# A change to a kernel

A Trainium2 kernel in raw Bass. Each change is traced through the code before it is run; then its result is given, and at the end why.

## The inputs

From the reference program:

~~~python
D_MODEL = 1024
BATCH = 1
SEQ = 128
DEPTH = 1
DEC_BATCH = 1
DEC_SEQ = 1024
PAST_LEN = 128
GRID_W = 64
GLA_HEADS = 4
GLA_KEY = D_MODEL // 2
GLA_VAL = D_MODEL
GLA_DK = GLA_KEY // GLA_HEADS
GLA_DV = GLA_VAL // GLA_HEADS
GATE_RANK = 16
GLA_TAU = 16.0
GLA_CHUNK = 64
S5_WIDTH = D_MODEL
S5_GROUP = 16
S5_GROUPS = S5_WIDTH // S5_GROUP
S5_STATE = 64
S5_CHUNK = 128
LRU_WIDTH = 3 * D_MODEL // 2
LRU_BLOCK = 128
LRU_BLOCKS = LRU_WIDTH // LRU_BLOCK
LRU_CONV = 4
LRU_C = 8.0
MLP_HIDDEN = 4 * D_MODEL
ALPHA = (2.0 * DEPTH) ** 0.25
BETA = (8.0 * DEPTH) ** -0.25
IN_WIDTHS = (GLA_KEY, GLA_KEY, GLA_VAL, GLA_VAL, 2 * GATE_RANK, S5_WIDTH, LRU_WIDTH, LRU_WIDTH, 3 * D_MODEL)
IN_COLS = sum(IN_WIDTHS)
kernel_name = "hybrid_gla_s5_rglru_flow_step"
F32 = jnp.float32
~~~

The reference program's inputs, by name, type and shape:

~~~text
x_prompt: float32 [1, 128, 1024]
x_sample: float32 [1, 1024, 1024]
state_gla: float32 [1, 1, 2, 4, 128, 256]
state_s5_re: float32 [1, 1, 2, 64, 64]
state_s5_im: float32 [1, 1, 2, 64, 64]
state_lru: float32 [1, 1, 2, 1536]
c: float32 [1, 1024]
c_ctx: float32 [1024]
w_ada: float32 [1, 1024, 6144]
b_ada: float32 [1, 6144]
w_in: float32 [1, 1024, 10272]
gla_w_gate: float32 [1, 2, 16, 512]
gla_b_gate: float32 [1, 2, 512]
gla_norm_g: float32 [1, 1024]
s5_lam_re: float32 [1, 2, 64, 64]
s5_lam_im: float32 [1, 2, 64, 64]
s5_log_step: float32 [1, 2, 64]
s5_b_re: float32 [1, 64, 64, 16]
s5_b_im: float32 [1, 64, 64, 16]
s5_c_re: float32 [1, 64, 16, 64]
s5_c_im: float32 [1, 64, 16, 64]
s5_d: float32 [1, 1024]
s5_w_glu: float32 [1, 1024, 1024]
lru_conv_w: float32 [1, 4, 1536]
lru_conv_b: float32 [1, 1536]
lru_w_a: float32 [1, 2, 12, 128, 128]
lru_b_a: float32 [1, 2, 1536]
lru_w_i: float32 [1, 2, 12, 128, 128]
lru_b_i: float32 [1, 2, 1536]
lru_lam: float32 [1, 2, 1536]
w_br_gla: float32 [1, 1024, 1024]
w_br_s5: float32 [1, 1024, 1024]
w_br_lru: float32 [1, 1536, 1024]
w_out: float32 [1, 1024, 1024]
ln1_g: float32 [1, 1024]
ln1_b: float32 [1, 1024]
ln2_g: float32 [1, 1024]
ln2_b: float32 [1, 1024]
w_mlp_in: float32 [1, 1024, 4096]
w_mlp_out: float32 [1, 4096, 1024]
~~~

## The kernel

This version passes the check below. Parts that the changes do not touch are left out, as marked.

~~~python
from contextlib import ExitStack
import numpy as np
import concourse.bass as bass
from concourse import mybir
F32 = mybir.dt.float32
F32R = mybir.dt.float32r
I32 = mybir.dt.int32
ALU = mybir.AluOpType
ACT = mybir.ActivationFunctionType
P = 128
D = 1024
KD = D // P
TC = 128
TS = 1024
T = TC + TS
NB = 3
# ... lines 17 to 21 left out
HEADS = 4
DK = 128
# ... lines 24 to 26 left out
GCH = 64
# ... lines 28 to 38 left out
GROUPS = 64
S5P = 64
S5I = 16
SCH = 8
NCH = T // SCH
# ... lines 44 to 48 left out
UW = 1024
PROJ0 = 7
AHEAD = 3
# ... lines 52 to 57 stand in the diff
(PC_W, PC_B, PC_BA, PC_BI, PC_C, PC_H0, PC_NEG, PC_NEG2) = (0, 4, 5, 7, 9, 11, 13, 15)
NPC = 17
class Chain:
    def __init__(self, eng, sem, i=0, per=0):
        self.eng, self.sem, self.base, self.per, self.n = eng, sem, i * per, per, 0
    def mark(self, ins):
        ins.then_inc(self.sem, 1)
        self.n += 1
    def sync(self):
        self.eng.wait_ge(self.sem, self.base + self.n)
    def __call__(self, ins):
        self.mark(ins)
        self.sync()
    def end(self):
        assert self.n == self.per, (self.n, self.per)
def move(dve, out, in_):
    return dve.tensor_scalar(out, in_, 1.0, None, ALU.mult)
def grid_table(pos_r, pos_c, k):
    if k < KD // 2:
        return pos_r[:, k, :].unsqueeze(2).to_broadcast([P, ROWS, GRID_W])
    return pos_c[:, k - KD // 2, :].unsqueeze(1).to_broadcast([P, ROWS, GRID_W])
def rev(ap):
# ... lines 80 to 95 stand in the diff
        self.zero = ctx.enter_context(nc.sbuf_tensor("zero", [P, 1], F32))[:, 0:1]
        self.psum = ctx.enter_context(nc.psum_tensor("bank", [P, 8 * 512], F32))
        self.bank = [self.psum[:, i * 512:(i + 1) * 512] for i in range(8)]
        self.stage, self.sems = 1, []
    def weight_buffers(self, ctx):
        self.raw, self.hi, self.lo = ([ctx.enter_context(self.nc.sbuf_tensor(f"w{self.stage}_{part}{s}", [P, UW], dt)) for s in range(2)]
                                      for part, dt in (("raw", F32), ("hi", F32R), ("lo", F32R)))
    def sem(self, name):
        self.sems.append(self.nc.alloc_semaphore(name=f"stage{self.stage}_{name}"))
        return self.sems[-1]
# ... lines 106 to 109 left out
def low_parts(pool, lo, raw, hi):
    for x in range(0, UW, UW // 4):
        part = slice(x, x + UW // 4)
        ins = pool.tensor_tensor(lo[:, part], raw[:, part], hi[:, part].bitcast(F32), ALU.subtract)
    return ins
class Stream:
    def __init__(self, core, name):
        self.core = core
        self.raw, self.hi, self.lo = [r[:] for r in core.raw], core.hi, core.lo
        self.raw_in = [core.sem(f"{name}_raw_in{s}") for s in range(2)]
        self.hi_done = core.sem(f"{name}_hi_done")
        self.split_done = core.sem(f"{name}_split_done")
        self.proj_done = core.sem(f"{name}_proj_done")
        self.bank_free = [core.sem(f"{name}_bank_free{s}") for s in range(2)]
# ... lines 124 to 131 left out
    def split(self, pool, u, par, q, groups_before, width=UW, used=None):
# ... lines 133 to 141 left out
        pool.tensor_tensor(self.lo[par][:, w], self.raw[par][:, w], self.hi[par][:, w].bitcast(F32),
                           ALU.subtract).then_inc(self.split_done, 1)
# ... lines 144 to 148 left out
    def split_lo(self, pool, u, par):
        pool.wait_ge(self.hi_done, u + 1)
        low_parts(pool, self.lo[par], self.raw[par], self.hi[par]).then_inc(self.split_done, 1)
    def project(self, pe, u, par, q, rhi, rlo, set_=None, nk=KD, k0=0, wait_split=True, start=True, stop=True,
# ... lines 153 to 156 left out
        for b in range(NB):
            if start:
                sem, base = free or (self.bank_free[set_], 3 * q)
                pe.wait_ge(sem, base + b + 1)
# ... lines 161 to 168 left out
def modulate_and_lru(core, hhi, hlo, mod, lctx, gctx):
    nc, dram = core.nc, core.dram
    with ExitStack() as ctx:
        ctx.callback(core.end_stage)
        def sb(name, shape, dt=F32):
            return ctx.enter_context(nc.sbuf_tensor(name, shape, dt))
        def sem(name):
            return core.sem(name)
        NSR, NSC = 4, 5
        S = Stream(core, "lru")
        with ExitStack() as early:
            def tmp_sb(name, shape):
                return early.enter_context(nc.sbuf_tensor(name, shape, F32))
            x = tmp_sb("x", [P, KD, T])
            pos_r = tmp_sb("pos_r", [P, KD // 2, ROWS])
            pos_c = tmp_sb("pos_c", [P, KD // 2, GRID_W])
            crow = tmp_sb("crow", [P, 2, D])
            prod = tmp_sb("prod", [P, D])
            dot = tmp_sb("dot", [P, NROW, 2])
# ... lines 188 to 195 stand in the diff
        xc_hi = sb("xc_hi", [P, T], F32R)
        xc_lo = sb("xc_lo", [P, T], F32R)
        rt = [sb(f"rt{d}", [P, T]) for d in range(2)]
# ... lines 199 to 237 left out
        with nc.Block() as block:
            @block.sync
            def _(sync):
# ... lines 241 to 300 left out
                for i in range(LBLK):
# ... lines 302 to 306 left out
                    if i == 2:
                        sync.dma_start(pre.wgate[0:64], dram["gla_wgate"]).then_inc(gla_small, 16)
                        sync.dma_start(pre.params[:], dram["gla_params"]).then_inc(gla_small, 16)
# ... lines 310 to 409 left out
            def _(act):
# ... lines 411 to 459 left out
                def decays(i):
# ... lines 461 to 463 left out
                    for d in range(2):
                        act.activation(at[d][:], rt[d][:], ACT.Exp, scale=params[:, i, PC_NEG + d:PC_NEG + d + 1])
                        act.activation(ht[d][:], rt[d][:], ACT.Exp,
                                       scale=params[:, i, PC_NEG2 + d:PC_NEG2 + d + 1]).then_inc(act_s, 1)
                    for d in range(2):
                        act.wait_ge(act_s, 2 * i + d + 1)
                        act.activation(rt[d][:], rt[d][:], ACT.Tanh,
                                       scale=params[:, i, PC_C + d:PC_C + d + 1]).then_inc(tanh_done, 1)
# ... lines 472 to 487 left out
                lam = params[:, :, PC_C:PC_C + 2]
# ... lines 489 to 538 left out
                for b in range(NB):
                    act.wait_ge(gla_mm, NB + b + 1)
                    act.activation(pre.q[:, b * BW:(b + 1) * BW], core.bank[AHEAD_BANK[NB + b]][:, 0:BW], ACT.Copy,
                                   scale=DK ** -0.5).then_inc(q_done, 1)
# ... lines 543 to 545 left out
            def _(dve):
                st = Chain(dve, dve_s)
                def coefficients():
                    dve.wait_ge(z_done, 2)
                    lam = params[:, :, PC_C:PC_C + 2]
# ... lines 551 to 577 left out
                def low_part(i):
                    dve.wait_ge(xh_done, i + 1)
                    dve.tensor_tensor(xc_lo[:, 0:TC], xc[i % 2][:, 0:TC], xc_hi[:, 0:TC].bitcast(F32), ALU.subtract)
                    dve.tensor_tensor(xc_lo[:, TC:T], xc[i % 2][:, XCS:XCS + TS], xc_hi[:, TC:T].bitcast(F32),
                                      ALU.subtract).then_inc(xl_done, 1)
# ... lines 583 to 611 left out
                def modulation():
# ... lines 613 to 632 left out
                    for n in range(NB * KD + 1):
                        if n < NB * KD:
# ... lines 635 to 637 left out
                            lo, hi = b * BW, (b + 1) * BW
# ... lines 639 to 643 left out
                        if n:
# ... lines 645 to 647 left out
                            dve.tensor_tensor(hlo[:, k, cols], h[(n - 1) % 4][:], hhi[:, k, cols].bitcast(F32),
                                              ALU.subtract).then_inc(lo_done, 1)
# ... lines 650 to 670 left out
                dve.scalar_tensor_tensor(pre.qd[:], pre.qd[:], 0.0, pre.ki[:], ALU.min, ALU.subtract).then_inc(forgot, 1)
                dve.wait_ge(forgot, 1)
                st(dve.tensor_tensor_scan(pre.ki[:], pre.run[:], pre.qd[:], 0.0, ALU.mult, ALU.add))
                half = pre.ki[:].rearrange("p (n x) -> p n x", x=P)[:, :, 0:GCH]
# ... lines 675 to 682 stand in the diff
        def sb(name, shape, dt=F32):
            return ctx.enter_context(nc.sbuf_tensor(name, shape, dt))
        def sem(name):
            return core.sem(name)
# ... lines 687 to 692 stand in the diff
        ki = [pre.ki, sb("ki1", [P, T])]
        mids = [pre.mids, sb("mids1", [P, NPAIR])]
        first = [sb(f"first{d}", [P, NPAIR]) for d in range(2)]
# ... lines 696 to 711 left out
        scale = sb("gla_scale", [P, BW])
        eps = sb("gla_eps", [P, 1])
        rr = [sb(f"rr{s}", [P, BW]) for s in range(2)]
        (small_in, state_in, band_mm, band_free, item_mm, free_act, free_dve, act_s, dve_s, ln_done, cum_done, ec_done, ke_done,
         k_free, gated, sc_mm, st_done, o_mm, o_done, sq_done, vs_done, rs_done, gm_done, rm_done, final_done, const_done) = (
            sem(n) for n in (
# ... lines 718 to 724 stand in the diff
        STEPS = [(0, n) for n in range(NPAIR)] + [(1, 0)] + [(1, n) for n in range(NPAIR - 1, 0, -1)]
        PIECES = ((0, 1, 2), (0, 2, 1))
        LAST = HEADS - 1
        FREED_AT = {n: s for s, (d, n) in enumerate(STEPS) if d}
        VALUES = [list(range(NPAIR))] + [[0, 8, 7, 6, 5, 4, 1, 2, 3]] * LAST
# ... lines 730 to 791 left out
        ITEM, FREED, AT_STEP = {}, [], {}
# ... lines 793 to 837 left out
        with nc.Block() as block:
            @block.sync
            def _(sync):
# ... lines 841 to 846 left out
                sync.sem_inc(item_mm, NB)
# ... lines 848 to 853 left out
                def load_cached(h):
                    if h:
                        sync.wait_ge(st_done, NSTEP * (h - 1) + NPAIR + 1)
                    for d in range(2):
                        sync.dma_start(cached[d][:], dram["state_gla"][HEADS * d + h]).then_inc(state_in, 16)
                def store_final(h, d):
                    sync.wait_ge(final_done, 2 * h + d + 1)
                    sync.dma_start(dram["new_gla"][HEADS * d + h], final[d][:]).then_inc(final_out[d], 16)
# ... lines 862 to 871 left out
                for e in range(2):
                    half = slice(e * S5P, (e + 1) * S5P)
                    sync.dma_start(lam[half, 2, :], dram["s5_step"][e].partition_broadcast(S5P)).then_inc(lam_in, 16)
                    for x in range(2):
                        sync.dma_start(lam[half, x, :], dram["s5_lam"][x, half]).then_inc(lam_in, 16)
# ... lines 877 to 891 left out
                for j in range(2 * NB):
                    store_y(LAST, j)
                for b in range(NB):
# ... lines 895 to 901 stand in the diff
                pool.memset(ones[:], 1.0 / DV).then_inc(const_done, 1)
                pool.memset(eps[:], 1e-5).then_inc(const_done, 1)
# ... lines 904 to 910 left out
            def _(pe):
# ... lines 912 to 924 left out
                def item(key):
# ... lines 926 to 955 left out
                    mm.then_inc(item_mm, 1)
                def scores(h, s):
# ... lines 958 to 964 left out
                    if d == 0:
                        pe.wait_ge(free_dve, value_freed(h, n))
                        if n % 3 == 0:
                            pe.wait_ge(free_act, FREED[ITEM["key", h, 0, PIECES[0].index(n // 3)]][1])
                    elif n == 0 or n % 3 == 2:
                        pe.wait_ge(free_act, FREED[ITEM["key", h, 1, PIECES[1].index(n // 3)]][1])
# ... lines 971 to 1007 left out
                for b in range(U_AHEAD):
# ... lines 1009 to 1014 left out
                    mm.then_inc(u_mm, 1)
# ... lines 1016 to 1018 left out
            def _(act):
# ... lines 1020 to 1025 left out
                def evac_band(n):
# ... lines 1027 to 1040 left out
                    elif h == LAST:
                        act.wait_ge(o_mm, NSTEP * LAST + NPAIR)
# ... lines 1043 to 1049 left out
                def evac_item(key):
# ... lines 1051 to 1054 left out
                    act.wait_ge(item_mm, ITEM[key] + 1)
# ... lines 1056 to 1066 left out
                    else:
# ... lines 1068 to 1071 left out
                        act.activation(scale[:], scale[:], ACT.Exp, scale=-0.5).then_inc(rs_done, 1)
                        return
                    ins.then_inc(free_act, 1)
                def log_gates(h, d):
                    act.wait_ge(free_act, FREED[ITEM["gate", h, d, NB - 1]][1])
# ... lines 1077 to 1079 left out
                def decays(h, d):
# ... lines 1081 to 1083 left out
                    act.activation(ki[d][:], ki[d][:], ACT.Exp, scale=-1.0 / GLA_TAU).then_inc(ec_done, 1)
                def square(h, b):
                    y = norm_band(b)
                    act.wait_ge(o_done, NSTEP * h + FREED_AT[max(NB * y, 1)] + 1)
                    if NB * h + b >= 2:
                        hb, bb = divmod(NB * h + b - 2, NB)
                        act.wait_ge(item_mm, ITEM["var", hb, 0, bb] + 1)
# ... lines 1091 to 1099 left out
                for h in range(HEADS):
                    for s in range(NSTEP):
# ... lines 1102 to 1113 left out
                        if h < LAST:
                            if s == 10:
                                log_gates(h + 1, 0)
                            if s == 13:
# ... lines 1118 to 1129 stand in the diff
                def accumulate(h, d):
                    a, c = qd[d][:], ki[d][:]
                    if d:
                        a, c = rev(a), rev(c)
                    st(dve.tensor_tensor_scan(c, run[:], a, 0.0, ALU.mult, ALU.add))
                    half = ki[d][:].rearrange("p (n x) -> p n x", x=P)[:, :, d * GCH:(d + 1) * GCH]
                    st(dve.tensor_copy(mids[d][:], half[:, :, 0 if d else GCH - 1]))
                    dve.tensor_tensor(half, half, mids[d][:].unsqueeze(2).to_broadcast([P, NPAIR, GCH]),
                                      ALU.subtract).then_inc(cum_done, 1)
# ... lines 1139 to 1150 left out
                def ended(h, d, x):
                    m = NB * (2 * h + d) + x
                    if m >= 2:
                        g, y = divmod(m - 2, NB)
                        dve.wait_ge(item_mm, ITEM["key", g // 2, g % 2, y] + 1)
# ... lines 1156 to 1163 left out
                def value(h, x):
# ... lines 1165 to 1167 left out
                    dve.wait_ge(item_mm, ITEM[key] + 1)
# ... lines 1169 to 1242 left out
                for h in range(HEADS):
                    for s in range(NSTEP):
# ... lines 1245 to 1283 left out
                        else:
                            if s in (14, 17):
                                spread(h, (s - 14) // 3)
                            if s == 16:
                                normalise(h, 0)
# ... lines 1289 to 1294 stand in the diff
                resonate(LAST, 2)
                resonate(LAST, 3)
                normalise(LAST, 2)
                resonate(LAST, 4)
                resonate(LAST, 5)
G4 = 4
# ... lines 1301 to 1307 stand in the diff
        def sb(name, shape, dt=F32):
            return ctx.enter_context(nc.sbuf_tensor(name, shape, dt))
        def sem(name):
            return core.sem(name)
# ... lines 1312 to 1317 left out
        LAST = NBT
        RESET = (NCC, NCS)
        S = Stream(core, "s5")
        S.raw, S.hi, S.lo = S.raw[::-1], S.hi[::-1], S.lo[::-1]
        pww = [sb(f"pww{c}", [P, GROUPS, SCH]) for c in "ri"]
        pq = [sb(f"pq{c}", [P, GROUPS, LAGS]) for c in "ri"]
        bb = [sb(f"bb{c}", [P, GROUPS, S5I]) for c in "ri"]
        cc = [sb(f"cc{c}", [P, GROUPS, S5I]) for c in "ri"]
# ... lines 1326 to 1329 left out
        mask = sb("mask", [P, NCH])
        ident = sb("s5_ident", [P, P])
        gate = [sb(f"gate{s}", [P, T]) for s in range(2)]
        up = [g[:].rearrange("p (s c) -> p s c", s=SCH) for g in gate]
# ... lines 1334 to 1342 stand in the diff
            blk = tmp_sb("blk", [P, P // S5I])
            blkt = tmp_sb("blkt", [P, P // S5I, S5I // 2])
            lagt = [tmp_sb(f"lagt{n}", [P, 4 * P]) for n in range(2)]
            lag0 = tmp_sb("lag0", [P, GROUPS * S5I // P, S5I])
            skip = tmp_sb("skip", [P, GROUPS * S5I // P, S5I])
            mul = tmp_sb("mul", [P, 8, 2, GROUPS])
# ... lines 1349 to 1351 left out
        wt = [sb(f"wt{c}", [P, G4 * P]) for c in "ri"]
        wtmp = sb("wtmp", [P, G4 * P])
        win = sb("win", [P, 2 * G4, P])
        HN = NCH + 2
        def out_weights(s):
            return [sb(f"ca{s}{c}", [P, G4 * LAGS * S5I]) for c in "ri"]
        def input_buffer(s):
            return sb(f"ub{s}", [P, G4, NCH])
# ... lines 1360 to 1366 stand in the diff
        coef = sb("coef", [P, G4, NCH])
        sb("s5_pad", [P, 8])
        ub, tab = [input_buffer(0)], [table_buffer(0)]
        hn = [sb(f"hn{s}", [P, 2, G4, HN]) for s in range(2)]
# ... lines 1371 to 1384 stand in the diff
        blk_clear = sem("blk_clear")
        tab_out = [sem(f"tab_out{s}") for s in range(2)]
# ... lines 1387 to 1419 left out
        with nc.Block() as block:
            @block.sync
            def _(sync):
# ... lines 1423 to 1429 left out
                for e in range(2):
                    half = slice(e * S5P, (e + 1) * S5P)
                    for c in range(2):
                        sync.dma_start(bb[c][half], dram["s5_b"][c]).then_inc(p_in, 16)
                        sync.dma_start(cc[c][half], dram["s5_c"][c]).then_inc(p_in, 16)
                sync.dma_start(init[:], dram["s5_init"]).then_inc(p_in, 16)
                sync.dma_start(ident[:], dram["ident"]).then_inc(p_in, 16)
                sync.dma_start(skip[:], dram["s5_skip"]).then_inc(p_in, 16)
# ... lines 1438 to 1442 left out
                def load_tab(n):
                    sync.wait_ge(tab_out[n // 4 % 2], 32 * (n // 8 + 1))
# ... lines 1445 to 1448 left out
                def store_tab(q):
                    sync.wait_ge(tab_done, q + 1)
                    dst = dram["s5_tab"][4 * q:4 * q + 4].rearrange("b p x g c -> p x b (g c)")
                    src = tabq[q % 2][:].rearrange("p x (b g) c -> p x b (g c)", b=4)
                    for x in range(2):
                        sync.dma_start(dst[:, x], src[:, x]).then_inc(tab_out[q % 2], 16)
# ... lines 1455 to 1462 left out
                sync.wait_ge(lag_done, 1)
                sync.dma_start(dram["kd"].rearrange("(b g) j d i -> (g j) b d i", g=P // S5I)[:, :, SCH - 1, :],
                               lag0[:]).then_inc(lag_out, 16)
# ... lines 1466 to 1474 left out
                sync.wait_ge(tab_out[0], 64)
# ... lines 1476 to 1479 left out
                sync.wait_ge(tab_out[1], 64)
                sync.wait_ge(lag_out, 16)
# ... lines 1482 to 1564 left out
            def _(pe):
# ... lines 1566 to 1632 left out
                pe.wait_ge(bb_done, 1)
                pe.wait_ge(p_in, 16 * 11)
# ... lines 1635 to 1640 left out
                mm.then_inc(lag_mm, 1)
                for b in range(BANDS_U // 2, BANDS_U + LEAD - HELD):
                    band(b)
                pe.wait_ge(lag_done, 1)
# ... lines 1645 to 1647 left out
                for n in range(LAST + 1):
# ... lines 1649 to 1660 left out
                    if n:
                        outputs(n - 1)
                    for b in bands(n, 3):
# ... lines 1664 to 1676 stand in the diff
                        S.split_hi(act, u + 2, u % 2, u // 2 + 1, (band_done, 3 * (u + 2)))
                def input_powers(c):
                    act.activation(pww[c][H1, :, ::-1], pw[c][H1, 0:SCH, :].rearrange("p l g -> p g l"), ACT.Copy)
                    act.activation(pww[c][H2], pw[c][H2, 0:SCH, :].rearrange("p l g -> p g l"), ACT.Copy).then_inc(pq_done, 1)
                def output_powers(c):
                    act.activation(pq[c][H1], pw[c][H1].rearrange("p l g -> p g l"), ACT.Copy)
                    act.activation(pq[c][H2, :, 0:1], pw[c][H2, 0:1, :].rearrange("p l g -> p g l"), ACT.Copy)
                    act.activation(pq[c][H2, :, SCH:0:-1], pw[c][H2, 1:LAGS, :].rearrange("p l g -> p g l"),
                                   ACT.Copy).then_inc(pq_done, 1)
# ... lines 1686 to 1695 left out
                def evac_gate(n):
# ... lines 1697 to 1708 left out
                    if b == NB - 1:
                        act.wait_ge(band_free, n + 1)
                        act.dma_start(dram["gates"][j], gate[par][:]).then_inc(gate_out[par], 16)
# ... lines 1712 to 1726 left out
                def resets(n):
# ... lines 1728 to 1734 left out
                    act.activation(h[H2, :, :, NCH], init[H2, :, gs], ACT.Copy).then_inc(hn_done, 1)
# ... lines 1736 to 1750 left out
                def b_blocks(n):
                    gs = slice(n * G4, (n + 1) * G4)
                    for c in range(2):
                        act.activation(bblk[n % 2][c][H1, :, 0:S5I], bb[c][H1, gs, :], ACT.Copy)
                        ins = act.activation(bblk[n % 2][c][H2, :, S5I:2 * S5I], bb[c][H2, gs, :], ACT.Copy)
                    ins.then_inc(bblk_done, 1)
# ... lines 1757 to 1763 stand in the diff
                    if b in (9, 10):
                        output_powers(b - 9)
                for b in range(BANDS_U, BANDS_U + LEAD - HELD):
                    evac_gate(b)
                act.wait_ge(tab_done, 1)
                act.wait_ge(pool_s, 4)
                evac_t(0)
                act.wait_ge(blk_clear, 1)
                b_blocks(0)
# ... lines 1773 to 1778 stand in the diff
                        evac_gate(b)
                    if n + 1 < NBT:
                        evac_t(n + 1)
# ... lines 1782 to 1797 left out
            @block.vector
            def _(dve):
# ... lines 1800 to 1855 stand in the diff
                st.mark(TT(ptmp[0][:], fi, bb[0][:], M))
                st(TT(ptmp[1][:], fi, bb[1][:], M))
# ... lines 1858 to 1862 left out
                dve.sem_inc(bb_done, 1)
# ... lines 1864 to 1897 left out
                def lag_zero():
# ... lines 1899 to 1905 left out
                    dve.wait_ge(lag_mm, 1)
# ... lines 1907 to 1917 left out
                    dve.sem_inc(lag_done, 1)
                for q in range(4):
# ... lines 1920 to 1922 left out
                    if q >= 2:
                        dve.wait_ge(tab_out[q % 2], 32)
                    st(move(dve, tq[:, :, :, 0], mul[:, 0, :, gs]))
                    for k in range(8):
                        n = 2 ** k
                        cnt = min(n, NCH - n)
# ... lines 1929 to 1933 left out
                        st(TT(x, tq[:, ::-1, :, 0:cnt], ms, M))
                        st(TT(dst, dst, x, A_))
                    st(dve.memset(tq[H2, :, :, RESET[1] - 1:RESET[1]], 0.0))
                    dve.sem_inc(tab_done, 1)
                    if q == 0:
# ... lines 1939 to 1952 stand in the diff
                        dve.wait_ge(item_done, Y_ITEM[n - 2] + 1 + 1)
                    c4 = [v3(x[:], LAGS) for x in ca[n % 2]]
                    x4 = v3(catmp[:], LAGS)
                    cqb = [pq[c][:, gs, :].unsqueeze(3).to_broadcast([P, G4, LAGS, S5I]) for c in range(2)]
                    ccb = [cc[c][:, gs, :].unsqueeze(2).to_broadcast([P, G4, LAGS, S5I]) for c in range(2)]
# ... lines 1958 to 1964 left out
                def states(n):
# ... lines 1966 to 1990 left out
                    for x in range(2):
# ... lines 1992 to 1994 left out
                        st.mark(TT(h[H1, x, :, 2:HN], rt[0][H1], rt[1][H1], op))
                        st(TT(h[H2, x, :, NCH - 1::-1], rt[0][H2], rt[1][H2], op))
                    st.sync()
                    dve.sem_inc(rot_done, 1)
# ... lines 1999 to 2004 stand in the diff
    nc, dram = core.nc, core.dram
    with ExitStack() as ctx:
        ctx.callback(core.end_stage)
        def sb(name, shape, dt=F32):
            return ctx.enter_context(nc.sbuf_tensor(name, shape, dt))
        def sem(name):
            return core.sem(name)
# ... lines 2012 to 2036 left out
        (used, filled, hi_f, glu_done, dve_s, merged_done) = (
            sem(n) for n in ("used", "filled", "hi_f", "glu_done", "dve_s", "merged_done"))
# ... lines 2039 to 2152 left out
        def fill_dve(dve, n, src=None, slot=None, f=None):
# ... lines 2154 to 2157 left out
            lo, hi = ylo[:, slot, :], yhi[:, slot, :].bitcast(F32)
            if len(src.shape) == 3:
                lo, hi = (x.rearrange("p (c t) -> p c t", t=SCH) for x in (lo, hi))
            dve.tensor_tensor(lo, src, hi, ALU.subtract).then_inc(filled, 1)
        with nc.Block() as block:
# ... lines 2163 to 2375 left out
            def _(act):
# ... lines 2377 to 2468 left out
                def high(b, ks):
                    for k in ks:
                        act.wait_ge(xh_done, KD * b + k + 1)
                        for c, c0, c1 in parts(b):
                            ins = act.activation(sq[:, k, c0 - b * BW:c1 - b * BW], x1[:, k, c0:c1], ACT.Identity,
                                                 scale=gmod[:, k, c:c + 1], bias=bmod[:, k, c:c + 1])
# ... lines 2475 to 2546 left out
            def _(dve):
# ... lines 2548 to 2653 left out
                def centre(q, b):
                    dve.wait_ge(mean_mm, q + 1)
                    for half in range(2):
                        xb = x1[:, half * KD // 2:(half + 1) * KD // 2, band_cols(b)]
                        dve.tensor_tensor(xb, xb, core.bank[6][:, 0:BW].unsqueeze(1).to_broadcast([P, KD // 2, BW]),
                                          ALU.subtract).then_inc(cent_done, 1)
# ... lines 2660 to 2666 left out
                def spread_halves(q):
                    dve.wait_ge(var_mm, q)
                    for half in range(2):
                        dve.wait_ge(sq_done, 2 * q + half + 1)
# ... lines 2671 to 2681 left out
                def low(b, k):
                    dve.wait_ge(h_hi, KD * b + k + 1)
                    dve.tensor_tensor(ylo[:, k, band_cols(b)], sq[:, k, :], yhi[:, k, band_cols(b)].bitcast(F32),
                                      ALU.subtract).then_inc(lo_done, 1)
                def evac_in(n):
# ... lines 2687 to 2690 left out
                    dve.tensor_tensor(ylo[:, KD + j, band_cols(b)], asq, yhi[:, KD + j, band_cols(b)].bitcast(F32),
                                      ALU.subtract).then_inc(alo_done, 1)
# ... lines 2693 to 2766 left out
def build(nc, dram):
    with ExitStack() as ctx:
        core = Core(nc, ctx, dram)
        mod = ctx.enter_context(nc.sbuf_tensor("mod", [P, 6 * KD, 2], F32))
        with ExitStack() as hctx:
            hhi = hctx.enter_context(nc.sbuf_tensor("hhi", [P, KD, T], F32R))
            hlo = hctx.enter_context(nc.sbuf_tensor("hlo", [P, KD, T], F32R))
# ... lines 2774 to 2782 stand in the diff
def units(w, tiles):
    k, m = w.shape
    return np.ascontiguousarray(w.reshape(k // P, P, m // P, P).transpose(2, 1, 0, 3)).reshape(m // P, P, k)[tiles]
# ... lines 2786 to 2796 left out
def layout(a):
# ... lines 2798 to 2800 left out
    part = [w_in[:, cols[n]:cols[n + 1]] for n in range(9)]
    q, k, v, r, glr, u, lx, ly, gates = part
# ... lines 2803 to 2832 left out
    wgate = np.zeros((64, HEADS, DK), np.float32)
# ... lines 2834 to 2848 left out
    st = np.stack([f["state_s5_re"][0, 0], f["state_s5_im"][0, 0]])
# ... lines 2850 to 2878 left out
    for name, shape in SCRATCH.items():
        dram[name] = nc.dram_tensor(f"mid_{name}", shape, F32, kind="Internal").ap()
    for name, shape in OUTPUTS.items():
# ... lines 2882 to 2889 left out
~~~

## The check

Each version is built for the chip and then run in the instruction-level simulator with its race detector on. The run must end, and the outputs must be finite and agree with the reference within bounds. A version can fail by a data race, a semaphore race, a deadlock, NaN or inf, wrong values, a read of memory that it has not written, or a refusal by the build. The simulator fills memory that was never written with NaN and refuses most reads of bytes that still belong to an earlier tile.

## Change 1, to the kernel above

~~~diff
--- before.py
+++ after.py
@@ -52,6 +52,9 @@
 AHEAD_BANK = (0, 1, 5, 6, 7, 2, 3, 4, 0)
 GATE_BANK = (0, 1, 5)
 AHEAD_UNITS = 5
+ROUND = 1.5 * 2.0 ** 23
+C1, C2 = 6.28125, 0.0019350051879882812
+C3 = 2 * np.pi - C1 - C2
 U_AHEAD = 3
 U_BANK = (0, 1, 2)
 PAD_SLACK = 32
@@ -80,16 +83,23 @@
     return ap[:, ::-1]
 class Early:
     COLS = 4 * T + HEADS * DK + 4 * HEADS + NPAIR + T // 2 + 2 * UW
-    def __init__(self, nc, ctx):
-        def sb(name, shape, dt=F32):
+    def __init__(self, nc, lctx, ctx):
+        def sb(name, shape, dt=F32, ctx=ctx):
             return ctx.enter_context(nc.sbuf_tensor(name, shape, dt))
-        self.glr, self.q = sb("glr", [P, T]), sb("q", [P, T])
-        self.wgate = sb("wgate", [P, HEADS, DK])
+        self.lam = sb("lam", [P, 3, GROUPS], ctx=lctx)
+        self.glr = sb("glr", [P, T], ctx=lctx)
+        self.wgate = sb("wgate", [P, HEADS, DK], ctx=lctx)
+        self.q = sb("q", [P, T])
         self.params = sb("gla_params", [P, HEADS, 4])
         self.qd, self.ki = sb("qd0", [P, T]), sb("ki0", [P, T])
         self.mids = sb("mids0", [P, NPAIR])
         self.run = sb("run", [P, T], mybir.dt.bfloat16)
         self.hi, self.lo = sb("gla_hi", [P, UW], F32R), sb("gla_lo", [P, UW], F32R)
+def powers_of(pre):
+    half = LAGS * GROUPS
+    pw = [pre.glr[:, c * half:(c + 1) * half].rearrange("p (l g) -> p l g", g=GROUPS) for c in range(2)]
+    flat = pre.wgate[:].rearrange("p h d -> p (h d)")
+    return pw, [flat[:, n * GROUPS:(n + 1) * GROUPS] for n in range(8)]
 class Core:
     def __init__(self, nc, ctx, dram):
         self.nc, self.ctx, self.dram = nc, ctx, dram
@@ -188,8 +198,7 @@
             wrow = [tmp_sb(f"wrow{s}", [P, D]) for s in range(NSR)]
             wcol = [tmp_sb(f"wcol{s}", [P, UW]) for s in range(NSC)]
             h = [tmp_sb(f"h{s}", [P, BW]) for s in range(4)]
-        s5_lam = lctx.enter_context(nc.sbuf_tensor("lam", [P, 3, GROUPS], F32))
-        pre = Early(nc, gctx)
+        pre = Early(nc, lctx, gctx)
         lx = sb("lx", [P, LXW])
         ly = [sb(f"ly{s}", [P, T]) for s in range(2)]
         xc = [sb(f"xc{s}", [P, XCW]) for s in range(2)]
@@ -675,8 +684,8 @@
                 st(dve.tensor_copy(pre.mids[:], half[:, :, GCH - 1]))
                 dve.tensor_tensor(half, half, pre.mids[:].unsqueeze(2).to_broadcast([P, NPAIR, GCH]),
                                   ALU.subtract).then_inc(cum_done, 1)
-        return pre, s5_lam
-def gla(core, hhi, hlo, pre, lam):
+        return pre
+def gla(core, hhi, hlo, pre):
     nc, dram = core.nc, core.dram
     with ExitStack() as ctx:
         ctx.callback(core.end_stage)
@@ -687,6 +696,8 @@
         S = Stream(core, "gla")
         whi = S.hi + [pre.hi]
         wlo = S.lo + [pre.lo]
+        lam = pre.lam
+        pw, sm = powers_of(pre)
         glr, wgate, params, q, run = pre.glr, pre.wgate, pre.params, pre.q, pre.run
         k = sb("k", [P, T])
         qd = [pre.qd, sb("qd1", [P, T])]
@@ -718,7 +729,7 @@
                 "small_in", "state_in", "band_mm", "band_free", "item_mm", "free_act", "free_dve", "act_s", "dve_s", "ln_done",
                 "cum_done", "ec_done", "ke_done", "k_free", "gated", "sc_mm", "st_done", "o_mm", "o_done", "sq_done", "vs_done",
                 "rs_done", "gm_done", "rm_done", "final_done", "const_done"))
-        lam_in, u_mm = sem("lam_in"), sem("u_mm")
+        lam_in, u_mm, act_p, trig, pw_done = (sem(n) for n in ("lam_in", "u_mm", "act_p", "trig", "pw_done"))
         y_out = [sem(f"y_out{b}") for b in range(NB)]
         final_out = [sem(f"final_out{d}") for d in range(2)]
         NSTEP = 2 * NPAIR
@@ -895,7 +906,7 @@
                     sync.wait_ge(y_out[b], 32 * HEADS)
                 for d in range(2):
                     sync.wait_ge(final_out[d], 16 * HEADS)
-                sync.wait_ge(lam_in, 16 * 6)
+                sync.wait_ge(pw_done, 1)
                 sync.wait_ge(u_mm, U_AHEAD)
             @block.gpsimd
             def _(pool):
@@ -1118,12 +1129,75 @@
                                 decays(h + 1, 0)
                         elif s in (13, 16):
                             square(h, (s - 13) // 3)
+                        if h == LAST and s == 6:
+                            act.wait_ge(lam_in, 16 * 6)
+                            act.wait_ge(item_mm, ITEM["gate", LAST, 1, NB - 1] + 1)
+                            act.activation(sm[0], lam[:, 2, :], ACT.Exp).then_inc(act_p, 1)
+                        if h == LAST and s == 8:
+                            act.wait_ge(trig, 1)
+                            act.activation(sm[1], sm[1], ACT.Exp).then_inc(act_p, 1)
+                            act.wait_ge(trig, 2)
+                            act.activation(sm[3], sm[2], ACT.Sin).then_inc(act_p, 1)
+                            act.activation(sm[4], sm[2], ACT.Sin, scale=0.5).then_inc(act_p, 1)
                 evac_item(TAIL[0])
                 square(LAST, 2)
                 evac_item(TAIL[1])
             @block.vector
             def _(dve):
                 st = Chain(dve, dve_s)
+                TT, TS_, STT = dve.tensor_tensor, dve.tensor_scalar, dve.scalar_tensor_tensor
+                M, A_, SB = ALU.mult, ALU.add, ALU.subtract
+                re, im = lam[:, 0, :], lam[:, 1, :]
+                s_ = sm
+                def angles():
+                    dve.wait_ge(act_p, 1)
+                    st(TT(s_[1], re, s_[0], M))
+                    dve.sem_inc(trig, 1)
+                    st(TT(s_[2], im, s_[0], M))
+                    st(TS_(s_[5], s_[2], 1 / (2 * np.pi), ROUND, M, A_))
+                    st(TS_(s_[5], s_[5], ROUND, None, SB))
+                    for cst in (C1, C2, C3):
+                        st(STT(s_[2], s_[5], -float(cst), s_[2], M, A_))
+                    st(TS_(s_[2], s_[2], 3.1415925, -3.1415925, ALU.min, ALU.max))
+                    dve.sem_inc(trig, 1)
+                def first_power():
+                    dve.wait_ge(act_p, 4)
+                    st(TT(s_[4], s_[4], s_[4], M))
+                    st(TS_(s_[4], s_[4], -2.0, 1.0, M, A_))
+                    st.mark(dve.memset(pw[0][:, 0, :], 1.0))
+                    st.mark(dve.memset(pw[1][:, 0, :], 0.0))
+                    st.mark(TT(pw[0][:, 1, :], s_[1], s_[4], M))
+                    st(TT(pw[1][:, 1, :], s_[1], s_[3], M))
+                def input_factors(part):
+                    ar, ai = pw[0][:, 1, :], pw[1][:, 1, :]
+                    if part == 0:
+                        st.mark(TT(s_[0], re, re, M))
+                        st(TT(s_[2], im, im, M))
+                        st(TT(s_[0], s_[0], s_[2], A_))
+                        st.mark(dve.reciprocal(s_[0], s_[0]))
+                        st(TS_(s_[5], ar, 1.0, None, SB))
+                        st.mark(TT(s_[2], s_[5], re, M))
+                        st(TT(s_[6], ai, im, M))
+                        return
+                    st(TT(s_[2], s_[2], s_[6], A_))
+                    st(TT(s_[6], s_[2], s_[0], M))
+                    st.mark(TT(s_[2], ai, re, M))
+                    st(TT(s_[7], s_[5], im, M))
+                    st(TT(s_[2], s_[2], s_[7], SB))
+                    st(TT(s_[7], s_[2], s_[0], M))
+                def powers(base):
+                    cnt = base
+                    pr = pw[0][:, base:base + 1, :].to_broadcast([P, cnt, GROUPS])
+                    pi = pw[1][:, base:base + 1, :].to_broadcast([P, cnt, GROUPS])
+                    xr, xi = pw[0][:, 1:1 + cnt, :], pw[1][:, 1:1 + cnt, :]
+                    orr, oi = pw[0][:, base + 1:base + 1 + cnt, :], pw[1][:, base + 1:base + 1 + cnt, :]
+                    a, b = (k[:, x * T // 2:x * T // 2 + cnt * GROUPS].rearrange("p (a g) -> p a g", g=GROUPS) for x in range(2))
+                    st.mark(TT(orr, pr, xr, M))
+                    st.mark(TT(a, pi, xi, M))
+                    st.mark(TT(oi, pr, xi, M))
+                    st(TT(b, pi, xr, M))
+                    st.mark(TT(orr, orr, a, SB))
+                    st(TT(oi, oi, b, A_))
                 def forget(h, d):
                     dve.wait_ge(ln_done, 2 * h + d + 1)
                     st(dve.scalar_tensor_tensor(qd[d][:], qd[d][:], 0.0, ki[d][:], ALU.min, ALU.subtract))
@@ -1289,6 +1363,16 @@
                             if s == 17:
                                 resonate(h, 0)
                                 resonate(h, 1)
+                            if s == 7:
+                                angles()
+                            if s == 9:
+                                first_power()
+                            if s in (10, 11):
+                                input_factors(s - 10)
+                            if 12 <= s < 15:
+                                powers(2 ** (s - 12))
+                            if s == 15:
+                                dve.sem_inc(pw_done, 1)
                 collect(LAST, NSTEP - 1)
                 normalise(LAST, 1)
                 spread(LAST, 2)
@@ -1301,7 +1385,7 @@
 NBT = GROUPS // G4
 LAGS = SCH + 1
 KW = SCH * S5I
-def s5_and_gates(core, hhi, hlo, lam):
+def s5_and_gates(core, hhi, hlo, pre):
     nc, dram = core.nc, core.dram
     with ExitStack() as ctx:
         ctx.callback(core.end_stage)
@@ -1334,9 +1418,7 @@
         with ExitStack() as early:
             def tmp_sb(name, shape):
                 return early.enter_context(nc.sbuf_tensor(name, shape, F32))
-            tmp_sb("lam_gap", [P, 3, GROUPS])
-            sm = [tmp_sb(f"sm{n}", [P, GROUPS])[:] for n in range(8)]
-            pw = [tmp_sb(f"pw{c}", [P, LAGS, GROUPS]) for c in "ri"]
+            pw, sm = powers_of(pre)
             ptmp = [tmp_sb(f"ptmp{n}", [P, GROUPS, S5I]) for n in range(2)]
             cs = [tmp_sb(f"cs{n}", [P, 2, GROUPS]) for n in range(2)]
             sq = tmp_sb("phsq", [P, 2, GROUPS])
@@ -1360,7 +1442,8 @@
         def table_buffer(s):
             return sb(f"tab{s}", [P, 2, G4, NCH])
         ca = [out_weights(0)]
-        bblk = [[sb(f"bblk{s}{c}", [P, G4, 2 * S5I]) for c in "ri"] for s in range(2)]
+        blocks = pre.wgate[:].rearrange("p h d -> p (h d)").rearrange("p (n g i) -> p n g i", n=4, i=2 * S5I)
+        bblk = [[blocks[:, 2 * s + c] for c in range(2)] for s in range(2)]
         catmp = sb("catmp", [P, G4 * LAGS * S5I])
         ca += [out_weights(1)]
         rt = [sb(f"rot{n}", [P, G4, NCH]) for n in range(2)]
@@ -1371,14 +1454,14 @@
         wias = [sb(f"wia{s}", [P, G4, P]) for s in range(2)]
         ub += [input_buffer(s) for s in (1, 2)]
         tab += [table_buffer(1)]
-        yb = [sb(f"yb{s}", [P, G4, NCH]) for s in range(2)]
+        yb = [pre.glr[:, s * G4 * NCH:(s + 1) * G4 * NCH].rearrange("p (g c) -> p g c", c=NCH) for s in range(2)]
         kst = [sb(f"kst{s}", [32, G4, KW]) for s in range(2)]
         v = sb("s5v", [P, 2, G4, NCH])
-        (p_in, act_p, trig, dve_s, pw_done, pq_done, bb_done, lag_mm, lag_done, lag_out, tab_done, tab_in0, tab_in1,
+        (p_in, dve_s, pq_done, bb_done, lag_mm, lag_done, lag_out, tab_done, tab_in0, tab_in1,
          band_done, band_free, item_done, item_free, w_done, w_free, wt_done, ca_done, pool_s, coef_done, bblk_done,
          scan_done, rot_done, fin_s, hn_done, kd_out, y_out0, y_out1, fin_out, const_done) = (
             sem(n) for n in (
-                "p_in", "act_p", "trig", "dve_s", "pw_done", "pq_done", "bb_done", "lag_mm", "lag_done", "lag_out",
+                "p_in", "dve_s", "pq_done", "bb_done", "lag_mm", "lag_done", "lag_out",
                 "tab_done", "tab_in0", "tab_in1", "band_done", "band_free", "item_done", "item_free", "w_done", "w_free",
                 "wt_done", "ca_done", "pool_s", "coef_done", "bblk_done", "scan_done", "rot_done", "fin_s", "hn_done",
                 "kd_out", "y_out0", "y_out1", "fin_out", "const_done"))
@@ -1664,13 +1747,6 @@
                         band(b)
             @block.scalar
             def _(act):
-                st = Chain(act, act_p)
-                st(act.activation(sm[0][:], lam[:, 2, :], ACT.Exp))
-                act.wait_ge(trig, 1)
-                st(act.activation(sm[1][:], sm[1][:], ACT.Exp))
-                act.wait_ge(trig, 2)
-                st(act.activation(sm[3][:], sm[2][:], ACT.Sin))
-                st(act.activation(sm[4][:], sm[2][:], ACT.Sin, scale=0.5))
                 def ahead(n):
                     u, b = divmod(n, NB)
                     if b == NB - 1 and u + 2 < UNITS:
@@ -1757,7 +1833,6 @@
                 for b in range(BANDS_U):
                     evac_u(b)
                     if b == 6:
-                        act.wait_ge(pw_done, 1)
                         act.wait_ge(p_in, 16 * 11)
                     if b in (6, 7):
                         input_powers(b - 6)
@@ -1773,6 +1848,7 @@
                 for b in range(BANDS_U + LEAD - HELD, BANDS_U + LEAD):
                     evac_gate(b)
                 act.wait_ge(tab_done, 4)
+                act.wait_ge(tab_out[0], 64)
                 decay(0)
                 for n in range(LAST + 1):
                     for b in bands(n, 0):
@@ -1800,56 +1876,7 @@
                 st = Chain(dve, dve_s)
                 TT, TS_, STT = dve.tensor_tensor, dve.tensor_scalar, dve.scalar_tensor_tensor
                 M, A_, SB = ALU.mult, ALU.add, ALU.subtract
-                re, im = lam[:, 0, :], lam[:, 1, :]
                 s_ = sm
-                dve.wait_ge(act_p, 1)
-                st(TT(s_[1], re, s_[0], M))
-                dve.sem_inc(trig, 1)
-                ROUND = 1.5 * 2.0 ** 23
-                C1, C2 = 6.28125, 0.0019350051879882812
-                C3 = 2 * np.pi - C1 - C2
-                st(TT(s_[2], im, s_[0], M))
-                st(TS_(s_[5], s_[2], 1 / (2 * np.pi), ROUND, M, A_))
-                st(TS_(s_[5], s_[5], ROUND, None, SB))
-                for cst in (C1, C2, C3):
-                    st(STT(s_[2], s_[5], -float(cst), s_[2], M, A_))
-                st(TS_(s_[2], s_[2], 3.1415925, -3.1415925, ALU.min, ALU.max))
-                dve.sem_inc(trig, 1)
-                dve.wait_ge(act_p, 4)
-                st(TT(s_[4], s_[4], s_[4], M))
-                st(TS_(s_[4], s_[4], -2.0, 1.0, M, A_))
-                st.mark(dve.memset(pw[0][:, 0, :], 1.0))
-                st.mark(dve.memset(pw[1][:, 0, :], 0.0))
-                st.mark(TT(pw[0][:, 1, :], s_[1], s_[4], M))
-                st(TT(pw[1][:, 1, :], s_[1], s_[3], M))
-                ar, ai = pw[0][:, 1, :], pw[1][:, 1, :]
-                st.mark(TT(s_[0], re, re, M))
-                st(TT(s_[2], im, im, M))
-                st(TT(s_[0], s_[0], s_[2], A_))
-                st.mark(dve.reciprocal(s_[0], s_[0]))
-                st(TS_(s_[5], ar, 1.0, None, SB))
-                st.mark(TT(s_[2], s_[5], re, M))
-                st(TT(s_[6], ai, im, M))
-                st(TT(s_[2], s_[2], s_[6], A_))
-                st(TT(s_[6], s_[2], s_[0], M))
-                st.mark(TT(s_[2], ai, re, M))
-                st(TT(s_[7], s_[5], im, M))
-                st(TT(s_[2], s_[2], s_[7], SB))
-                st(TT(s_[7], s_[2], s_[0], M))
-                for base, lo, cnt in ((1, 1, 1), (2, 1, 2), (4, 1, 4)):
-                    pr = pw[0][:, base:base + 1, :].to_broadcast([P, cnt, GROUPS])
-                    pi = pw[1][:, base:base + 1, :].to_broadcast([P, cnt, GROUPS])
-                    xr, xi = pw[0][:, lo:lo + cnt, :], pw[1][:, lo:lo + cnt, :]
-                    orr, oi = pw[0][:, base + lo:base + lo + cnt, :], pw[1][:, base + lo:base + lo + cnt, :]
-                    a, b = (x[:].rearrange("p g i -> p (g i)")[:, 0:cnt * GROUPS].rearrange("p (a g) -> p a g", g=GROUPS)
-                            for x in ptmp)
-                    st.mark(TT(orr, pr, xr, M))
-                    st.mark(TT(a, pi, xi, M))
-                    st.mark(TT(oi, pr, xi, M))
-                    st(TT(b, pi, xr, M))
-                    st.mark(TT(orr, orr, a, SB))
-                    st(TT(oi, oi, b, A_))
-                dve.sem_inc(pw_done, 1)
                 dve.wait_ge(p_in, 16 * 11)
                 fr = s_[6].unsqueeze(2).to_broadcast([P, GROUPS, S5I])
                 fi = s_[7].unsqueeze(2).to_broadcast([P, GROUPS, S5I])
@@ -1939,14 +1966,14 @@
                         lag_zero()
                         for s in range(2):
                             for c in range(2):
-                                st.mark(dve.memset(bblk[s][c][:], 0.0))
+                                st.mark(dve.memset(bblk[s][c], 0.0))
                         st.sync()
                         dve.sem_inc(blk_clear, 1)
                 dve.wait_ge(tab_out[0], 64)
-                for s in range(2):
+                def clear(s):
                     st.mark(dve.memset(hn[s][:, :, :, 0:2], 0.0))
-                    st.mark(dve.memset(hn[s][:, :, :, NCH:HN], 0.0))
-                st.sync()
+                    st(dve.memset(hn[s][:, :, :, NCH:HN], 0.0))
+                clear(0)
                 def output_weights(n):
                     gs = slice(n * G4, (n + 1) * G4)
                     if n >= 2:
@@ -1999,6 +2026,7 @@
                 for n in range(NBT):
                     if n == 1:
                         dve.wait_ge(const_done, 1)
+                        clear(1)
                     output_weights(n)
                     states(n)
 def merge_and_mlp(core, mod, x1):
@@ -2774,9 +2802,9 @@
             core.weight_buffers(hctx)
             with ExitStack() as lctx:
                 with ExitStack() as gctx:
-                    pre, lam = modulate_and_lru(core, hhi, hlo, mod, lctx, gctx)
-                    gla(core, hhi, hlo, pre, lam)
-                s5_and_gates(core, hhi, hlo, lam)
+                    pre = modulate_and_lru(core, hhi, hlo, mod, lctx, gctx)
+                    gla(core, hhi, hlo, pre)
+                s5_and_gates(core, hhi, hlo, pre)
         x1 = ctx.enter_context(nc.sbuf_tensor("x1", [P, KD, T], F32))
         core.weight_buffers(ctx)
         merge_and_mlp(core, mod, x1)
~~~

### Trace

1. Hunks in order.
 - Constants `ROUND`, `C1`, `C2`, `C3` become module names.
 - `Early` takes `lctx`. `lam`, `glr` and `wgate` live on it through the S5 stage, and `powers_of` views `glr` as `pw` and `wgate` as `sm`.
 - `gla` takes over angles, first power, factors and powers. It uses semaphores `act_p`, `trig`, `pw_done` and scratch in `k`.
 - `s5_and_gates` drops `lam_gap`, `sm`, `pw` from `early`. `bblk` moves into `wgate` and `yb` into `glr`.
 - The S5 ACT and DVE preambles go. ACT gains `act.wait_ge(tab_out[0], 64)` before `decay(0)`. The clearing of `hn[1]` moves to `n == 1`.
 - `build` passes `pre`.

2. Shapes of the views. `half = LAGS * GROUPS` = 9·64 = 576 and 2·576 = 1152 = T, so `pw` fills `glr` exactly. `wgate` has 4·128 = 512 columns, giving eight `sm` slots of 64. `yb` needs 2·4·144 = 1152 columns, and `bblk` 4·4·32 = 512. All fit exactly.

3. Are `wgate` and `glr` still read by PE when overwritten? ACT waits `ITEM["gate", LAST, 1, NB - 1] + 1` before writing `sm[0]`. DVE writes only after `act_p`, so it is ordered behind the same wait, and `pw` is written after `act_p` reaches 4. The printed lines put the gate items before these writes. DMA fills only `wgate[0:64]`, but every `sm` slot is written on all partitions before its read: slots 0, 1, 2, 5, then 3, 4, then 6, 7.

4. Handshake. ACT at s=6 raises `act_p` to 1. DVE at s=7 gives `trig` 1 and 2. ACT at s=8 waits 1, then 2, and raises `act_p` to 2, 3, 4. DVE at s=9 waits 4. Each value has one sequence of increments. Each `dve.sem_inc` follows a `st(...)` that waited, and a trailing increment alone signals no completion (Trainium skill, PSUM page, on sequencer instructions). No cycle shows in printed lines.

5. Powers by hand: base 1 writes lag 2 from lag 1; base 2 writes lags 3–4; base 4 writes lags 5–8. Scratch `a` is `k[:, 0:256]` and `b` is `k[:, 576:832]` at most. Could `k` still be needed at s=12 of the last head? Its reader in `keys` stands in omitted lines, on DVE itself; PE wants the d=1 key pieces at steps 9, 10 and 13. That is not decided by printed lines.

6. S5 layout. Removing 768 + 2048 + 4608 = 7424 bytes from `early` moves every later early tensor down against the tensors that reuse the space. Early offsets now:
 - `ptmp` 0–8192, `cs` –9216, `sq` –9728, `blk` –9760, `blkt` –10016
 - `lagt` –14112, `lag0` 14112–14624, `skip` –15136, `mul` –19232, then three omitted lines, among which `tabq` is expected.

 Reusing tensors:
 - `wt` 0–4096, `wtmp` –6144, `win` –10240, `ca[0]` 10240–12544 and 12544–14848
 - `catmp` –17152, `ca[1]` –21760, `rt` –26368, `coef` –28672, pad –28704
 - `ub` –31008, `tab` –35616, `hn[0]` –40288, `hn[1]` –44960.

7. Consistency of that layout. Before the change the pad ended at 30752 and `mul` at 26656. If the omitted lines place 4096 bytes before `tabq`, the first table began exactly at 30752, which explains the 32-byte pad. The new table zero then covers 23328–41760. It meets `coef`, matching the added wait before `decay(0)`; `hn[1]` crosses into table one, matching its move behind `const_done`. The printed changes agree with the sums.

8. `win` (6144–10240) now covers `blk`, `blkt` and the head of `lagt`, which `lag_zero` plausibly uses after the first `tab_done`. Does ACT's `evac_t(0)` write while they are read? PE runs `pe.wait_ge(lag_done, 1)` before the lines leading into its main loop. If the transposes sit there, this is ordered. The lines are left out; no finding.

9. `lag0` at 14112–14624 now lies inside the imaginary half of `ca[0]`, 12544–14848. Its reader is a DMA: `sync.wait_ge(lag_done, 1)`, then `sync.dma_start(dram["kd"]..., lag0[:]).then_inc(lag_out, 16)`. Its end is known only from `lag_out` at 16. The writer of `ca[0]` is DVE in `output_weights(0)`, whose `c4` views span all 576 columns per component.
 What does DVE wait for first? `dve.wait_ge(tab_out[0], 64)`, `clear(0)`, then `output_weights(0)`; the `n >= 2` wait does not apply and `const_done` is waited for only at n == 1.

10. Does `tab_out[0]` at 64 imply that the `lag0` store has finished? Those 64 are the two stores of q=0 and the two of q=2. The Trainium skill (DMA page) says two DMAs through the same queue are not ordered in completion and that only the full completion semaphore shows it. Sync itself waits `lag_out` only after `sync.wait_ge(tab_out[1], 64)`, with nothing from that point reaching DVE before n == 1. So DVE's write of `ca[0]` and the DMA's read of `lag0` have no order.

11. Was this covered before? `lag0` then lay at 21536–22048. With `bblk` in place, `ca[1]` held 19200–23808, so the overlap was with `ca[1]`, first written at n=1 after `const_done`. That wait stands behind sync's `lag_out` wait, as far as the omitted increment allows. The shift moved the overlap from slot 1 to slot 0, and the new waits follow `tab_out` only.

12. Weighing. Views, handshake and power arithmetic hold. The overlap of `lag0` with `ca[0]` rests on printed shapes and holds unless the three omitted lines allocate lasting space before `wt`. It is unordered on every schedule, though probably far apart in time, so a detector of ordering would report it rather than values going wrong. The `k` scratch is a lesser doubt. The forecast is a data race between the `lag0` store and the first output weights.

Verdict before the run: it fails with a data race (chance of passing: 20 in 100).

### Result

The version passed the check.

## Why change 1 passed

A near version read memory that it had not written, or went out of bounds:

~~~text
RuntimeError: Attempt to read data for sbuf tensor mul (id: 142) accessed memory that's potentially conflicting with
  - bblk0r (line 1393, 
~~~

From that version to this one:

~~~diff
--- before.py
+++ after.py
@@ -1443,5 +1443,6 @@
             return sb(f"tab{s}", [P, 2, G4, NCH])
         ca = [out_weights(0)]
-        bblk = [[sb(f"bblk{s}{c}", [P, G4, 2 * S5I]) for c in "ri"] for s in range(2)]
+        blocks = pre.wgate[:].rearrange("p h d -> p (h d)").rearrange("p (n g i) -> p n g i", n=4, i=2 * S5I)
+        bblk = [[blocks[:, 2 * s + c] for c in range(2)] for s in range(2)]
         catmp = sb("catmp", [P, G4 * LAGS * S5I])
         ca += [out_weights(1)]
@@ -1848,4 +1849,5 @@
                     evac_gate(b)
                 act.wait_ge(tab_done, 4)
+                act.wait_ge(tab_out[0], 64)
                 decay(0)
                 for n in range(LAST + 1):
@@ -1965,12 +1967,12 @@
                         for s in range(2):
                             for c in range(2):
-                                st.mark(dve.memset(bblk[s][c][:], 0.0))
+                                st.mark(dve.memset(bblk[s][c], 0.0))
                         st.sync()
                         dve.sem_inc(blk_clear, 1)
                 dve.wait_ge(tab_out[0], 64)
-                for s in range(2):
+                def clear(s):
                     st.mark(dve.memset(hn[s][:, :, :, 0:2], 0.0))
-                    st.mark(dve.memset(hn[s][:, :, :, NCH:HN], 0.0))
-                st.sync()
+                    st(dve.memset(hn[s][:, :, :, NCH:HN], 0.0))
+                clear(0)
                 def output_weights(n):
                     gs = slice(n * G4, (n + 1) * G4)
@@ -2025,4 +2027,5 @@
                     if n == 1:
                         dve.wait_ge(const_done, 1)
+                        clear(1)
                     output_weights(n)
                     states(n)
~~~

The easiest break is the reuse of the `early` bytes. Dropping `lam_gap`, `sm` and `pw` moves every later early tensor down by 768 + 2048 + 4608 = 7424 bytes, so by the printed shapes `mul` falls from 22560–26656 to 15136–19232.

In the near version `bblk` was still four tensors of 512 bytes after `ca[0]`, at 14848–16896. `bblk0r` at 14848–15360 then overlaps the first bytes of `mul`. DVE clears `bblk` inside `if q == 0:`, while `move(dve, tq[:, :, :, 0], mul[:, 0, :, gs])` still reads `mul` for q = 1 to 3. The message, cut off after `bblk0r`, names this pair; which read stopped is likely q = 1. In the kernel before the change the same block lay over the tail of `ptmp`, all of `cs` and the first half of `sq`, so `mul` was clear of it.

The passing version takes the blocks from `pre.wgate`. Those 512 columns are the `sm` slots, whose printed last uses precede `bb_done`, and they lie outside the shifted region. `catmp` now covers part of `mul`, but it is written in `output_weights`, on the same engine, after all four q rounds. The other differing lines touch neither `bblk` nor `mul`: the wait before `decay(0)` and the later `clear(1)` fit `coef` and `hn[1]` lying over the tables, if step 7 places those rightly.

The rule is the checker's, from the message: most reads, under the earlier name, of bytes that a later tensor has written are refused. Reuse alone is allowed, as `catmp` over `mul` shows.

The trace in hindsight. Step 9's "known only from `lag_out`" and step 10's lack of order went wrong, and with them step 12's "unordered on every schedule" and its forecast of a race. The overlap of `lag0` (14112–14624) with `ca[0]` is right, but "have no order" was taken from half of the Trainium skill's DMA rule. That page says a later descriptor's completion on one engine's queue guarantees that an earlier one has finished reading, though not writing. The hazard here is a read of `lag0` before a write.

The `lag0` store and the table stores are Sync DMAs over 128 partitions, so each uses all 16 engines. The full `tab_out[0]` count of 64 therefore covers the reads, if the q = 2 stores are issued after the `lag0` store; that order is likely, since `lag_zero()` runs at q = 0. The run reported no race there; no chip was run.

Step 6 listed `mul` at 15136–19232 but never placed the old `bblk` at 14848–16896 beside it, so the reason for the move to `wgate` went unasked.

Step 5 leaves out the key wait at step 16 (n = 2), which repeats that of n = 0.

To carry over. When a change removes tensors from a scoped arena, recompute the offsets of those that remain against every tensor reusing the space, and check each pair's last read against first write. Where a DMA's source is overwritten, distinguish finished reading from finished writing before calling same-queue order absent.
